# A change to a kernel

A Trainium2 kernel in Tile. Each change is traced through the code before it is run; then its result is given, and at the end why.

## The inputs

From the reference program:

~~~python
D_MODEL = 1024
BATCH = 1
SEQ = 512
DEPTH = 2
N_MIXERS = 2
PLE_DIM = 256
D_FF = 4 * D_MODEL
EPS = 1e-6
HG_KDIM = 128
HG_HEADS = D_MODEL // HG_KDIM
HG_VDIM = D_MODEL // HG_HEADS
HG_QK = HG_HEADS * HG_KDIM
HG_V = HG_HEADS * HG_VDIM
HG_CHUNK = 64
N_HGRN = (DEPTH + 1) // 2
MLA_HEADS = 16
MLA_Q_RANK = 384
MLA_KV_RANK = 256
MLA_NOPE = 128
MLA_ROPE = 64
MLA_V = 128
ROPE_BASE = 10000.0
Q_BLOCK = 128
N_MLA = DEPTH // 2
DEPTH_2 = 1
N_MEM = 256
MIX_WIDTH = D_MODEL
DA_WIDTH = MIX_WIDTH // 2
CV_WIDTH = MIX_WIDTH - DA_WIDTH
DA_HEADS = 4
DA_VDIM = DA_WIDTH // DA_HEADS
DA_QKDIM = DA_VDIM // 2
ROT_DIM = DA_QKDIM // 4
ROPE_THETA = 500000.0
CV_KERNEL = 31
X_HEADS = 4
X_HEAD_DIM = D_MODEL // X_HEADS
D_FF_2 = 2816
FFN_KERNEL = 3
Q_COLS = DA_HEADS * 2 * DA_QKDIM
K_COLS = DA_HEADS * 2 * DA_QKDIM
V_COLS = DA_HEADS * DA_VDIM
CV_COLS = 2 * CV_WIDTH
IN_COLS = Q_COLS + K_COLS + V_COLS + CV_COLS
_drawn_inputs = setup_inputs
def setup_inputs(seed=0):
    out = dict(first_inputs(seed))
    for name, value in second_inputs(seed + 1).items():
        if name != "x":
            out[name + "_2"] = value
    return out
def setup_inputs(seed=0):
    import zlib
    import numpy as np
    out = dict(_drawn_inputs(seed))
    spreads = {}
    factors = {'mla_q_norm': 7.23,
     'norm_mix_g_2': 8.0,
     'lam_q1_2': 8.0,
     'lam_k1_2': 8.0,
     'lam_q2_2': 8.0,
     'lam_k2_2': 8.0,
     'subln_g_2': 8.0,
     'cv_dw_b_2': 8.0,
     'cv_ln_g_2': 8.0,
     'cv_ln_b_2': 8.0,
     'norm_cross_g_2': 8.0,
     'norm_mem_g_2': 8.0,
     'norm_ffn_g_2': 8.0,
     'norm_final_g_2': 2.857}
    for name, (base, spread) in spreads.items():
        noise = np.random.default_rng([zlib.crc32(name.encode()), seed]).standard_normal(out[name].shape)
        drawn = base * np.exp(spread * noise) if base else spread * noise
        out[name] = __import__('jax').numpy.asarray(drawn.astype(out[name].dtype))
    for name, factor in factors.items():
        out[name] = (out[name] * factor).astype(out[name].dtype)
    return out
~~~

## The kernel

This version passes the check below. Parts that the changes do not touch are left out, as marked.

~~~python
from contextlib import ExitStack
import numpy as np
import concourse.bass as bass
import concourse.tile as tile
from concourse import mybir
from concourse._compat import with_exitstack
from concourse.masks import make_identity
F32 = mybir.dt.float32
F32R = mybir.dt.float32r
I32 = mybir.dt.int32
U8 = mybir.dt.uint8
AF = mybir.ActivationFunctionType
ALU = mybir.AluOpType
AX = mybir.AxisListType
MUL, ADD, SUB, MAX = ALU.mult, ALU.add, ALU.subtract, ALU.max
P = 128
S = 512
D = 1024
KT = D // P
NT = S // P
EPS = 1e-6
HALF = [slice(0, 256), slice(256, 512)]
FULL = slice(0, 512)
# ... lines 24 to 34 left out
def kernel_body(ctx: ExitStack, tc: tile.TileContext, I: dict, out: bass.AP, stop=None, dump=None):
    nc = tc.nc
    PSUM = bass.MemoryType.PSUM
    def pool(st, name, bufs=1, **kw):
        return st.enter_context(tc.tile_pool(name=name, bufs=bufs, **kw))
    const = pool(ctx, "const")
    wraw = pool(ctx, "wraw", 2)
    wsp = pool(ctx, "wsp", 6)
# ... lines 43 to 45 left out
    small = pool(ctx, "small", 4)
    banks = {}
    bank_st = [None]
    def psum_plan(**plan):
        if bank_st[0] is not None:
            bank_st[0].close()
        bank_st[0] = ExitStack()
        banks.clear()
        for name, bufs in plan.items():
            banks[name] = bank_st[0].enter_context(
                tc.tile_pool(name="ps_" + name, bufs=bufs, space=PSUM, reuse_waits="tile"))
    ctx.callback(lambda: bank_st[0].close())
    psum_plan(mm=6, st=2)
    def phase():
        st = ExitStack()
        return st
    def ppool(st, name, bufs=1, **kw):
        return st.enter_context(tc.tile_pool(name=name, bufs=bufs, reuse_waits="tile", **kw))
    act, dve, pe, dma = nc.scalar, nc.vector, nc.tensor, nc.sync
    def r32(ap):
        return ap.bitcast(F32)
    def bank(name="mm"):
        return banks[name].tile([P, 512], F32, tag=name, name=name)
    def sbank():
        return bank("st")
    def T(dtype=F32):
        return tmp.tile([P, 512], dtype, tag="t", name="t")
    def xtile(dtype=F32R):
        return xp.tile([P, 512], dtype, tag="x", name="x")
    ident = const.tile([P, P], F32, name="ident")
    make_identity(nc, ident)
    ones = const.tile([P, 2], F32, name="ones")
# ... lines 78 to 83 left out
        raw = const.tile([P, P], F32, tag="graw", name="graw", bufs=2)
# ... lines 85 to 88 left out
        ps = sbank()
# ... lines 90 to 101 left out
    def gcol(name, i):
        return gains[name][:, i:i + 1]
    def rsqrt_col(ms_ps, n, inv_d, tag="y"):
        ms = small.tile([P, n], F32, tag="ms", name="ms")
        dve.tensor_scalar(ms, ms_ps, inv_d, EPS, op0=MUL, op1=ADD)
        yi = small.tile([P, n], I32, tag="yi", name="yi")
        dve.tensor_scalar(yi, ms.bitcast(I32), -0.5, 0x5F1FFFF9, op0=MUL, op1=ADD)
        y = yi.bitcast(F32)
        for it, (c0, c1) in enumerate(RSQRT_STEPS):
            a = small.tile([P, n], F32, tag="nr_a", name="nr_a")
            dve.scalar_tensor_tensor(a, ms, c1, y, op0=MUL, op1=MUL)
            b = small.tile([P, n], F32, tag="nr_b", name="nr_b")
            dve.tensor_tensor(b, a, y, op=MUL)
            y2 = small.tile([P, n], F32, tag=tag if it else "nr_y", name="nr_y")
            dve.scalar_tensor_tensor(y2, b, c0, y, op0=ADD, op1=MUL)
            y = y2
        return y
# ... lines 119 to 122 left out
    def bcast(ps, c0, y, nt, y0=0):
        for i in range(nt):
            pe.matmul(ps[:, c0 + i * P:c0 + (i + 1) * P], lhsT=y[:, y0 + i:y0 + i + 1].to_broadcast([P, P]),
                      rhs=ident, start=True, stop=True)
    def sqacc(acc, src, first, sl, src_sl=None):
        s = src[:, sl if src_sl is None else src_sl]
        if first:
            act.activation(acc[:, sl], s, AF.Square)
        else:
            sq = T()
            act.activation(sq[:, sl], s, AF.Square)
            dve.tensor_tensor(acc[:, sl], acc[:, sl], sq[:, sl], op=ADD)
    def rstd_of(acc, sl, inv_d, tag="y"):
        t0, nt = sl.start // P, (sl.stop - sl.start) // P
        ps = sbank()
        col_sums(ps, 0, acc, t0, nt)
        return rsqrt_col(ps[:, :nt], nt, inv_d, tag)
    def wload(src, eng=None):
        raw = wraw.tile([P, 2048], F32, tag="raw", name="raw")
        shp = src.shape
        n = 1
        for s in shp[1:]:
            n *= s
        v = raw[:, :n]
        if len(shp) == 3:
            v = v.rearrange("p (a b) -> p a b", a=shp[1])
        elif len(shp) == 4:
            v = v.rearrange("p (a b c) -> p a b c", a=shp[1], b=shp[2])
        (eng or dma).dma_start(out=v, in_=src)
        return v
    def wsplit(src):
        a, b = src.shape[1], src.shape[2]
        hi = wsp.tile([P, 1024], F32R, tag="hi", name="hi")
        lo = wsp.tile([P, 1024], F32R, tag="lo", name="lo")
# ... lines 157 to 159 left out
        dve.tensor_tensor(lv, src, r32(hv), op=SUB)
# ... lines 161 to 163 left out
    def col_units(w, c0, ncols, cw=128):
        v = wview(w)
        kt = v.shape[1]
        per = 2048 // kt
        res = []
        for c in range(c0, c0 + ncols, per):
            n = min(per, c0 + ncols - c)
            raw = wload(v[:, :, c:c + n])
            for u in range(0, n, 1024 // kt):
                un = min(1024 // kt, n - u)
                res.append(wsplit(raw[:, :, u:u + un]))
        return res
    def mm3(ps, a, b, start, stop):
        m = pe.matmul(ps, lhsT=a[0], rhs=b[0], start=start, stop=False)
        pe.matmul(ps, lhsT=a[0], rhs=b[1], start=False, stop=False)
        pe.matmul(ps, lhsT=a[1], rhs=b[0], start=False, stop=stop)
        return m
    def ws(u, k, c=slice(0, 128)):
        return u[0][:, k, c], u[1][:, k, c]
    def xs(x, k, sl=FULL):
        return x[0][k][:, sl], x[1][k][:, sl]
    def split_act(dst, src, sl=FULL, scale=None):
        hi, lo = dst
        if scale is None:
            act.copy(hi[:, sl], src)
            dve.tensor_tensor(lo[:, sl], src, r32(hi[:, sl]), op=SUB)
        else:
            act.activation(hi[:, sl], src, AF.Copy, scale=scale)
            dve.scalar_tensor_tensor(lo[:, sl], src, scale, r32(hi[:, sl]), op0=MUL, op1=SUB)
# ... lines 193 to 202 left out
    def vtile(tag):
        return vec.tile([P, S], F32, tag=tag, name=tag, bufs=1 if tag == "bc" else 2)
    def done(tag, src, tiles=KT):
        if stop == tag:
            for i in range(tiles):
                dma.dma_start(out=out[i], in_=src[i])
            return True
        return False
    def bc_sbuf(acc, inv_d, dst, sl=FULL, scale=None):
        y = rstd_of(acc, sl, inv_d)
        nt = (sl.stop - sl.start) // P
        ps = sbank()
# ... lines 215 to 220 left out
        ps = sbank()
# ... lines 222 to 236 left out
            raw = wraw.tile([P, 2048], F32, tag="raw", name="raw")
# ... lines 238 to 243 left out
    with ExitStack() as st:
        xin = ppool(st, "xin", 4)
        xt = [xin.tile([P, D], F32, tag="xin", name="xin") for _ in range(NT)]
# ... lines 247 to 262 left out
        for t in range(NT):
            sq = xin.tile([P, D], F32, tag="sqx", name="sqx", bufs=1)
            act.activation(sq, xt[t], AF.Square, accum_out=ms0[:, t:t + 1])
        rs = rsqrt_col(ms0, NT, 1.0 / D)
    st = phase()
# ... lines 268 to 312 left out
    psum_plan(go=1, gu=2, ga=2, st=1, mm=2)
    def hg_v(pr):
        raw = wload(wview(hgw)[:, :, 3072 + pr * 256:3072 + (pr + 1) * 256])
# ... lines 316 to 328 left out
    def hg_proj(hd):
        us = hg_u.pop(hd) if hd in hg_u else hg_units(hd)
        res = []
# ... lines 332 to 356 left out
    def gla(hd):
# ... lines 358 to 431 left out
        sq = T()
# ... lines 433 to 436 left out
        ps = sbank()
        bcast(ps, 0, y, NT)
        yt = xtile(F32)
        dve.tensor_tensor(yt, og, ps, op=MUL)
# ... lines 441 to 460 left out
    xy = new_x()
# ... lines 462 to 464 left out
    psum_plan(mm=6, st=2)
    def sq_tile(sl):
        return T()
    def proj_post(w, x, gpost, i0, gpre, j0, mt, evac, pre):
        acc = vtile("acc")
        units = col_units(w, 0, 512)
        pss = [bank() for _ in range(4)]
# ... lines 472 to 477 left out
        units = col_units(w, 512, 512)
        acc2 = vtile("acc") if gpre is not None else None
        xn = None
        for sl in HALF:
# ... lines 482 to 487 left out
            if xn is None:
                xn = new_x()
# ... lines 490 to 493 left out
    def by_halves(units, x, n):
        pss = [bank() for _ in range(n)]
# ... lines 496 to 503 left out
    def mlp(i, x, acc_in, first_units, pre, mid=None):
        w1, w2 = I["w_mlp_in"][i], I["w_mlp_out"][i]
        w2v = wview(w2)
        with ExitStack() as st:
# ... lines 508 to 512 left out
            def make_u(c, n, ps):
# ... lines 514 to 517 left out
                hi, lo = xtile(), xtile()
# ... lines 519 to 522 left out
            def w1_step(c):
                units = first_units if c == 0 else col_units(w1, c * 512, 512)
                if c == 0:
                    pss = by_halves(units, x, 4)
# ... lines 527 to 535 left out
            def w2_units(c):
                res = []
# ... lines 538 to 541 left out
            def w2_step(c):
                units = w2_units(c)
# ... lines 544 to 560 left out
            units = w2_units(7)
            u = us.pop(7)
            acc = vtile("acc")
            xn = None
            for sl in HALF:
# ... lines 566 to 572 left out
                if xn is None:
                    xn = new_x()
                else:
                    units_g = col_units(I["w_ple_gate"][i], 0, 512)
                post_chain(m, acc, sl, "post_mlp_norm", i * 8, xn, None, 0, None)
            if done(f"mlp{i}", h):
                return None, None, None
            gpre, j0 = ("pre_mix_norm", 8) if i == 0 else ("norm_mix_g_2", 0)
            wg = I["w_ple_gate"][i]
            acc = vtile("acc")
            acc2 = vtile("acc")
            def gate(n, ps, sl, first):
                g = T()
                act.activation(g[:, sl], ps, AF.Sigmoid)
                dve.tensor_tensor(m[n][:, sl], g[:, sl], e[n][:, sl], op=MUL)
                sqacc(acc, m[n], first, sl)
            pss = by_halves(units_g, xn, 4)
            for n in range(4):
                gate(n, pss[n], FULL, n == 0)
            units = col_units(wg, 512, 512)
            x2 = None
            for sl in HALF:
                for n in range(4):
                    ps = bank()
                    for k in range(KT):
                        mm3(ps[:, 0:256], ws(units[n], k), xs(xn, k, sl), k == 0, k == KT - 1)
# ... lines 599 to 605 left out
    def ple_e(i, ep):
        wp = wview(I["w_ple_proj"][i])
        pin = wraw.tile([P, 2048], F32, tag="raw", name="raw")
        pv = pin[:, :1024].rearrange("p (t d) -> p t d", t=NT)
        dma.dma_start(out=pv, in_=I["p"][i, 0].rearrange("(t p) d -> p t d", p=P))
        px = ([], [])
        for k in range(2):
            ps = sbank()
            for t in range(NT):
                pe.transpose(ps[:, t * P:(t + 1) * P], pv[:, t, k * P:(k + 1) * P], ident)
            a, b = T(F32R), T(F32R)
            split_act((a, b), ps)
            px[0].append(a)
            px[1].append(b)
        raw = wload(wp)
        units = [wsplit(raw[:, :, q * 512:(q + 1) * 512]) for q in range(2)]
        e = []
        for n in range(KT):
            ps = bank()
            for k in range(2):
                mm3(ps, ws(units[n // 4], k, slice((n % 4) * P, (n % 4 + 1) * P)), xs(px, k), k == 0, k == 1)
            et = ep.tile([P, S], F32, tag="e", name="e")
            act.copy(et, ps)
            e.append(et)
        return e
    with ExitStack() as st:
        mp = ppool(st, "mp0", 8)
        mt = [mp.tile([P, S], F32, tag="m", name="m") for _ in range(KT)]
        x, acc, nxt = proj_post(I["hg_w_out"][0], xy, "post_mix_norm", 0, "pre_mlp_norm", 0, mt, evac_copy,
                                lambda: col_units(I["w_mlp_in"][0], 0, 512))
    if done("mix0", h):
        return
    def mla_in_units():
        wi = wview(I["mla_w_in"][0])
        raw = wload(wi[:, :, 384:640])
        units = [wsplit(raw[:, :, 0:128]), wsplit(raw[:, :, 128:256])]
        raw = wload(wi[:, :, 640:704])
        kr_hi = wsp.tile([P, 1024], F32R, tag="hi", name="hi").rearrange("p (a b) -> p a b", a=8)
        kr_lo = wsp.tile([P, 1024], F32R, tag="lo", name="lo").rearrange("p (a b) -> p a b", a=8)
        for c in (slice(0, 64), slice(64, 128)):
            act.copy(kr_hi[:, :, c], raw)
            dve.tensor_tensor(kr_lo[:, :, c], raw, r32(kr_hi[:, :, c]), op=SUB)
        units.append((kr_hi, kr_lo))
        units += col_units(I["mla_w_in"][0], 0, 384)
        return units
# ... lines 651 to 656 left out
    def trig(dst, ang, turn, sc):
        dve.tensor_scalar(sc, ang, 1.0 / TWO_PI, turn, op0=MUL, op1=ADD)
        dve.tensor_scalar(sc, sc, MAGIC, None, op0=ADD)
        dve.tensor_scalar(sc, sc, -MAGIC, None, op0=ADD)
        dve.scalar_tensor_tensor(dst, sc, -C1, ang, op0=MUL, op1=ADD)
        dve.scalar_tensor_tensor(dst, sc, -C2, dst, op0=MUL, op1=ADD)
        dve.scalar_tensor_tensor(dst, sc, -C3, dst, op0=MUL, op1=ADD)
        if turn:
            dve.tensor_scalar(dst, dst, turn * TWO_PI, None, op0=ADD)
        dve.tensor_scalar(dst, dst, PI_LO, -PI_LO, op0=ALU.min, op1=MAX)
        act.activation(dst, dst, AF.Sin)
    trig_st = phase()
    trigp = ppool(trig_st, "trigp")
    tabs = {}
    def mla_tables():
        cosT = trigp.tile([P, S], F32, name="cosT")
        sinT = trigp.tile([P, S], F32, name="sinT")
        posi = T(I32)
        nc.gpsimd.dma_start(out=posi, in_=I["positions"][0:1, :].to_broadcast([P, S]))
        ang = T()
        dve.tensor_copy(ang, posi)
        dve.tensor_scalar(ang, ang, ctab[:, 0:1], None, op0=MUL)
        sc = T()
        trig(cosT, ang, 0.25, sc)
        sc = T()
# ... lines 682 to 684 left out
    x, acc, units = mlp(0, x, acc, nxt, mla_in_units, mla_tables)
    if x is None:
        return
    if done("ple0", h):
        return
    hsave = ctx.enter_context(tc.tile_pool(name="hsave", bufs=1, space=bass.MemoryType.DRAM)).tile(
        [KT, P, S], F32, name="hsave")
    for f in range(KT):
        nc.gpsimd.dma_start(out=hsave[f], in_=h[f])
    h_st[0].close()
    stA = phase()
    op_ = ppool(stA, "oTp", 16, side="right")
    oT = []
    st = phase()
    tp = ppool(st, "tp", 4)
    pq = ppool(st, "pq", 3)
    cosT, sinT = tabs["cos"], tabs["sin"]
    bc = vtile("bc")
    def rope(t, sl=FULL):
        sw = T()
        for j in range(4):
            o = j ^ 1
            act.copy(sw[32 * j:32 * j + 32, sl], t[32 * o:32 * o + 32, :])
        r = T()
        dve.tensor_tensor(r[:, sl], t, cosT[:, sl], op=MUL)
        dve.tensor_tensor(sw[:, sl], sw[:, sl], sinT[:, sl], op=MUL)
        dve.tensor_tensor(r[:, sl], r[:, sl], sw[:, sl], op=ADD)
        return r
    krh, krl = xtile(), xtile()
    ckv, cq = new_x(2), new_x(3)
    def lat_norm(tiles, dst, gname, width, sl):
        acc = vtile("acc")
        for j, t in enumerate(tiles):
            sqacc(acc, t, j == 0, sl)
        y = rstd_of(acc, sl, 1.0 / width)
        ps = sbank()
        bcast(ps, 0, y, 2)
        for j, t in enumerate(tiles):
            dve.tensor_tensor(t[:, sl], t[:, sl], ps[:, 0:256], op=MUL)
            split_act((dst[0][j], dst[1][j]), t[:, sl], sl, gcol(gname, j))
    for sl in HALF:
        lat = []
        for a in range(0, 6, 2):
            pss = [bank(), bank()]
            for k in range(KT):
                for c in range(2):
                    mm3(pss[c][:, 0:256], ws(units[a + c], k), xs(x, k, sl), k == 0, k == KT - 1)
            if a == 0:
                bc_sbuf(acc, 1.0 / D, bc, sl)
            for c in range(2):
                t = (tp.tile([P, S], F32, tag="pt", name="lat") if a + c < 4
                     else pq.tile([P, S], F32, tag="p", name="lat"))
                dve.tensor_tensor(t[:, sl], pss[c][:, 0:256], bc[:, sl], op=MUL)
# ... lines 738 to 742 left out
        split_act((krh, krl), kr[:, sl], sl)
    wuq = wview(I["mla_w_uq"][0]).rearrange("p k (g h c) -> p g k h c", h=2, c=192)
    wukv = wview(I["mla_w_ukv"][0])
    SCALE = 192.0 ** -0.5
    heads = {}
    def wsplit4(src):
        a, b, c = src.shape[1:]
        n = a * b * c
        hi = wsp.tile([P, 1024], F32R, tag="hi", name="hi")
        lo = wsp.tile([P, 1024], F32R, tag="lo", name="lo")
        hv = hi[:, :n].rearrange("p (a b c) -> p a b c", a=a, b=b)
        lv = lo[:, :n].rearrange("p (a b c) -> p a b c", a=a, b=b)
        act.copy(hv, src)
        dve.tensor_tensor(lv, src, r32(hv), op=SUB)
        return hv, lv
    def evac_split(ps, alloc=None):
        a, b = xtile(), xtile()
        split_act((a, b), ps)
        return a, b
    def mla_prep(g):
        raw = wraw.tile([P, 2048], F32, tag="raw", name="raw")
        rv = raw[:, :1152].rearrange("p (k h c) -> p k h c", k=3, h=2)
        dma.dma_start(out=raw[:, :1152].rearrange("p (k n) -> p k n", k=3),
                      in_=wview(I["mla_w_uq"][0])[:, :, g * 384:(g + 1) * 384])
        un = wsplit4(rv[:, :, :, 0:128])
        ur = wsplit4(rv[:, :, :, 128:192])
        raw2 = wload(wukv[:, :, g * 512:(g + 1) * 512])
        uk = wsplit(raw2)
        qst, vs = [], []
        def rope_part():
            ps = sbank()
            for k in range(3):
                mm3(ps, (ur[0][:, k].rearrange("p h c -> p (h c)"), ur[1][:, k].rearrange("p h c -> p (h c)")),
                    xs(cq, k), k == 0, k == 2)
            qr = rope(ps)
            for j in range(2):
                own, oth = slice(64 * j, 64 * j + 64), slice(64 - 64 * j, 128 - 64 * j)
                q = xtile()
                act.copy(q[own, :], qr[own, :])
                dve.tensor_tensor(q[oth, :], qr[own, :], r32(q[own, :]), op=SUB)
                qst.append(q)
        def v_part():
            for b in range(2):
                ps = sbank()
                for tt in range(2):
                    t = 2 * b + tt
                    for k in range(2):
                        hv = uk[0][:, k].rearrange("p (h c) -> p h c", h=2)[:, :, 128:256]
                        lv = uk[1][:, k].rearrange("p (h c) -> p h c", h=2)[:, :, 128:256]
                        mm3(ps[:, tt * 256:(tt + 1) * 256].rearrange("p (h c) -> p h c", h=2),
                            xs(ckv, k, slice(t * P, (t + 1) * P)), (hv, lv), k == 0, k == 1)
                vs.append(evac_split(ps))
        def head_part(j):
            ps = sbank()
            for k in range(2):
                mm3(ps, ws(uk, k, slice(j * 256, j * 256 + 128)), xs(ckv, k), k == 0, k == 1)
            kn = evac_split(ps)
            ps = sbank()
            for k in range(3):
                mm3(ps, (un[0][:, k, j], un[1][:, k, j]), xs(cq, k), k == 0, k == 2)
# ... lines 803 to 805 left out
    psum_plan(st=2, sc=3, pt=2, o=1)
    def mla_attn(hd):
        qn, qs, kn, vs = heads.pop(hd)
        j = hd % 2
        o_ps = bank("o")
        for hf in range(2):
            hi = tp.tile([P, 4, 256], F32R, tag="pt", name="pt")
            lo = tp.tile([P, 4, 256], F32R, tag="pt", name="pt")
            for qq in range(2):
                qb = 2 * hf + qq
                c = slice(qb * P, (qb + 1) * P)
                ps = bank("sc")
                mm3(ps, (qn[0][:, c], qn[1][:, c]), kn, True, False)
                pe.matmul(ps, lhsT=qs[:, c], rhs=krh, start=False, stop=False)
                pe.matmul(ps, lhsT=qs[:, c], rhs=krl, start=False, stop=True)
                mx = small.tile([P, 1], F32, tag="mx", name="mx")
                dve.tensor_reduce(mx, ps, axis=AX.X, op=MAX)
                nb = small.tile([P, 1], F32, tag="nb", name="nb")
                dve.tensor_scalar(nb, mx, -SCALE, None, op0=MUL)
                p_ = pq.tile([P, S], F32, tag="p", name="p")
                sm = small.tile([P, 1], F32, tag="sm", name="sm")
                act.activation(p_, ps, AF.Exp, bias=nb, scale=SCALE, accum_out=sm)
                rc = small.tile([P, 1], F32, tag="rc", name="rc")
                dve.reciprocal(rc, sm)
                dve.tensor_scalar(p_, p_, rc, None, op0=MUL)
                pt = bank("pt")
                for kt in range(4):
                    pe.transpose(pt[:, kt * P:(kt + 1) * P], p_[:, kt * P:(kt + 1) * P], ident)
                ptv = pt.rearrange("p (k q) -> p k q", k=4)
                qc = slice(qq * P, (qq + 1) * P)
                act.copy(hi[:, :, qc], ptv)
                dve.tensor_tensor(lo[:, :, qc], ptv, r32(hi[:, :, qc]), op=SUB)
            for kt in range(4):
                vo = (kt % 2) * 256 + j * P
                v = vs[kt // 2]
                mm3(o_ps[:, HALF[hf]], (v[0][:, vo:vo + P], v[1][:, vo:vo + P]), (hi[:, kt, :], lo[:, kt, :]),
                    kt == 0, kt == 3)
        o = op_.tile([P, S], F32, tag="oT", name="oT")
        act.copy(o, o_ps)
# ... lines 845 to 861 left out
    st.close()
    trig_st.close()
    if done("mlao", oT, 16):
        stA.close()
        return
    psum_plan(mm=6, st=2)
    wov = wview(I["mla_w_o"][0])
    st = phase()
    mp = ppool(st, "mp1", 8)
    mt = [mp.tile([P, S], F32, tag="m", name="m") for _ in range(KT)]
    xo = new_x()
    for k in range(8):
        split_act((xo[0][k], xo[1][k]), oT[k])
    for c in range(4):
        raw = wload(wov[:, 0:8, c * 256:(c + 1) * 256])
        for n in range(2):
            u = wsplit(raw[:, :, n * P:(n + 1) * P])
            ps = bank()
            for k in range(8):
                mm3(ps, ws(u, k), xs(xo, k), k == 0, k == 7)
            act.copy(mt[2 * c + n], ps)
    xo = new_x()
    for k in range(8):
        split_act((xo[0][k], xo[1][k]), oT[8 + k])
    stA.close()
    open_h()
    for f in range(KT):
        nc.gpsimd.dma_start(out=h[f], in_=hsave[f])
    def evac_add(dst, ps, n, sl):
        dve.tensor_tensor(dst[:, sl], dst[:, sl], ps, op=ADD)
    x, acc, nxt = proj_post(I["mla_w_o"][0][1024:2048], xo, "post_mix_norm", 8, "pre_mlp_norm", 8, mt, evac_add,
                            lambda: col_units(I["w_mlp_in"][1], 0, 512))
    st.close()
    if done("mix1", h):
        return
    w2iv = wview(I["w_in_2"][0])
    def u_units(jj):
        res = []
        for base in (1536, 2048):
            raw = wload(w2iv[:, :, base + jj * 256:base + (jj + 1) * 256])
            res.append([wsplit(raw[:, :, n * P:(n + 1) * P]) for n in range(2)])
        return [res[0][0], res[1][0], res[0][1], res[1][1]]
    x, acc, units = mlp(1, x, acc, nxt, lambda: u_units(0))
    if x is None:
# ... lines 906 to 916 stand in the diff
    lamv = msk.tile([P, 4, 64], F32, name="lamv")
    for j, n in enumerate(("lam_q1_2", "lam_k1_2", "lam_q2_2", "lam_k2_2")):
        nc.gpsimd.dma_start(out=lamv[:, j, :], in_=I[n][0:1, :].to_broadcast([P, 64]))
    lpair = lamv.rearrange("p (a b) d -> p a b d", b=2)
    dve.tensor_tensor(lpair[:, :, 0, :], lpair[:, :, 0, :], lpair[:, :, 1, :], op=MUL)
    lsum2 = small.tile([P, 2], F32, tag="lsum2", name="lsum2")
    dve.tensor_reduce(lsum2, lpair[:, :, 0, :], axis=AX.X, op=ADD)
    act.activation(lsum2, lsum2, AF.Exp)
    lam = msk.tile([P, 1], F32, name="lam")
    LAM_INIT = 0.8 - 0.6
    dve.tensor_scalar(lam, lsum2[:, 0:1], lsum2[:, 1:2], LAM_INIT, op0=SUB, op1=ADD)
    gsub = msk.tile([P, 1], F32, name="gsub")
    dve.tensor_scalar(gsub, gains["subln_g_2"], 1.0 - LAM_INIT, None, op0=MUL)
    posi = small.tile([P, NT], I32, tag="posi", name="posi")
    nc.gpsimd.dma_start(out=posi, in_=I["positions_2"][0].rearrange("(t p) -> p t", p=P))
    posf = small.tile([P, NT], F32, tag="posf", name="posf")
    dve.tensor_copy(posf, posi)
    ang2 = msk.tile([P, NT, 8], F32, name="ang2")
    cos2 = msk.tile([P, NT, 8], F32, name="cos2")
    sin2 = msk.tile([P, NT, 8], F32, name="sin2")
    scr2 = msk.tile([P, NT, 8], F32, name="scr2")
    for t in range(NT):
        dve.tensor_scalar(ang2[:, t, :], ctab[:, 4:12], posf[:, t:t + 1], None, op0=MUL)
    trig(cos2, ang2, 0.25, scr2)
    trig(sin2, ang2, 0.0, scr2)
    neg = msk.tile([P, P], F32, name="neg")
    nc.gpsimd.memset(neg, 0.0)
# ... lines 944 to 946 left out
    conv = []
    cw = gains["cv_dw_w_2"]
    def gate_conv(j, ps1, ps2):
        t1 = pp.tile([P, S], F32, tag="p", name="t1")
        dve.tensor_tensor(t1, ps1, bc, op=MUL)
        t2 = pp.tile([P, S], F32, tag="p", name="t2")
        dve.tensor_tensor(t2, ps2, bc, op=MUL)
        act.activation(t2, t2, AF.Sigmoid)
        c = cp.tile([P, S + 30], F32, tag="c", name="c")
        nc.gpsimd.memset(c[:, 0:30], 0.0)
        dve.tensor_tensor(c[:, 30:], t1, t2, op=MUL)
        cpad.append(c)
    def conv_taps(j, k0, k1):
        c = cpad[j]
        if k0 == 0:
            conv.append(cvp.tile([P, S], F32, tag="cv", name="cv"))
            act.activation(conv[j], c[:, 0:S], AF.Identity, scale=cw[:, j:j + 1], bias=gcol("cv_dw_b_2", j))
            k0 = 1
        for k in range(k0, k1):
            dve.scalar_tensor_tensor(conv[j], c[:, k:k + S], cw[:, 4 * k + j:4 * k + j + 1], conv[j], op0=MUL, op1=ADD)
    for jj in range(2):
        pss = by_halves(units if jj == 0 else u_units(jj), x, 4)
        for n in range(2):
            gate_conv(2 * jj + n, pss[2 * n], pss[2 * n + 1])
    def tok_proj(c0):
        pss = [bank() for _ in range(NT)]
        for q in range(2):
            raw = wload(w2iv[:, 4 * q:4 * q + 4, c0:c0 + 512])
            for uu in range(2):
                u = wsplit(raw[:, 2 * uu:2 * uu + 2, :])
                for kk in range(2):
                    k = 4 * q + 2 * uu + kk
# ... lines 979 to 988 stand in the diff
            cb = cos2[:, t:t + 1, :].to_broadcast([P, 8, 8])
            sb = sin2[:, t:t + 1, :].to_broadcast([P, 8, 8])
            r = [sp2.tile([P, 8, 8], F32, tag=f"r{n}", name=f"r{n}") for n in range(4)]
            g = nc.gpsimd
            g.tensor_tensor(r[0], t1, cb, op=MUL)
            g.tensor_tensor(r[1], t2, sb, op=MUL)
            g.tensor_tensor(r[2], t2, cb, op=MUL)
# ... lines 996 to 1024 stand in the diff
            rc = small.tile([P, 2], F32, tag="rc2", name="rc2")
            sm = small.tile([P, 2], F32, tag="sm2", name="sm2")
# ... lines 1027 to 1033 stand in the diff
                dve.tensor_reduce(mx, ps[:, :n], axis=AX.X, op=MAX)
                nb = small.tile([P, 1], F32, tag="nb", name="nb")
                dve.tensor_scalar(nb, mx, -0.125, None, op0=MUL)
                p_ = pp.tile([P, S], F32, tag="p", name="p")
                act.activation(p_[:, :n], ps[:, :n], AF.Exp, bias=nb, scale=0.125, accum_out=sm[:, c:c + 1])
                ps_.append(p_)
            dve.reciprocal(rc, sm)
            dve.tensor_tensor(rc[:, 1:2], rc[:, 1:2], lam, op=MUL)
# ... lines 1042 to 1062 stand in the diff
        act.activation(og, o, AF.Copy, scale=gsub)
        y = rstd_of(sq, FULL, 1.0 / 128)
# ... lines 1065 to 1155 stand in the diff
    def mxs(k, sl):
        o = 256 * (k % 2)
        return mx_[0][k // 2][:, o + sl.start:o + sl.stop], mx_[1][k // 2][:, o + sl.start:o + sl.stop]
    def kvtile():
        return kvp.tile([P, S], F32R, tag="kv", name="kv")
    for hh in range(4):
        us = col_units(I["w_ckv_2"][0], hh * 256, 256)
        ps = bank()
        for e in range(2):
            for k in range(KT):
                mm3(ps[:, HALF[e]], ws(us[e], k), mxs(k, HALF[0]), k == 0, k == KT - 1)
        t = T()
        dve.tensor_tensor(t.rearrange("p (e m) -> p e m", e=2), ps.rearrange("p (e m) -> p e m", e=2),
                          mbc[:, 0:256].rearrange("p (e m) -> p e m", e=1).to_broadcast([P, 2, 256]), op=MUL)
        a, b = kvtile(), kvtile()
        split_act((a, b), t)
        mk.append((a, b))
    wckv = wview(I["w_ckv_2"][0])
    for c in range(2):
        pss = [bank(), bank()]
        for q in range(2):
            raw = wload(wckv[:, 4 * q:4 * q + 4, 1024 + c * 512:1024 + (c + 1) * 512])
            for uu in range(2):
                u = wsplit(raw[:, 2 * uu:2 * uu + 2, :])
                for kk in range(2):
                    k = 4 * q + 2 * uu + kk
# ... lines 1182 to 1195 stand in the diff
        for k in range(KT):
            for n in range(4):
                mm3(pss[n], ws(units[n], k), xs(x, k), k == 0, k == KT - 1)
        if q == 0:
            bc = vtile("bc")
            bc_sbuf(acc, 1.0 / D, bc)
# ... lines 1202 to 1212 stand in the diff
        os_ = [bank(), bank()]
        for hf in range(2):
            ps = sbank()
            for qq in range(2):
                c = slice((2 * hf + qq) * P, (2 * hf + qq + 1) * P)
                for e in range(2):
                    mm3(ps[:, HALF[qq]], xs(qx, 2 * hh + e, c), (mk[hh][0][:, HALF[e]], mk[hh][1][:, HALF[e]]),
                        e == 0, e == 1)
            mx = small.tile([P, 2], F32, tag="mx2", name="mx2")
            dve.tensor_reduce(mx, ps.rearrange("p (q m) -> p q m", q=2), axis=AX.X, op=MAX)
            nb = small.tile([P, 2], F32, tag="nb2", name="nb2")
            dve.tensor_scalar(nb, mx, -1.0 / 16, None, op0=MUL)
            sm = small.tile([P, 2], F32, tag="sm2", name="sm2")
            p_ = pp.tile([P, S], F32, tag="p", name="p")
            for qq in range(2):
                act.activation(p_[:, HALF[qq]], ps[:, HALF[qq]], AF.Exp, bias=nb[:, qq:qq + 1], scale=1.0 / 16,
                               accum_out=sm[:, qq:qq + 1])
            rc = small.tile([P, 2], F32, tag="rc2", name="rc2")
            dve.reciprocal(rc, sm)
            for qq in range(2):
                dve.tensor_scalar(p_[:, HALF[qq]], p_[:, HALF[qq]], rc[:, qq:qq + 1], None, op0=MUL)
            pt = bank()
            for qq in range(2):
                for m_ in range(2):
                    pe.transpose(pt[:, m_ * 256 + qq * P:m_ * 256 + (qq + 1) * P],
                                 p_[:, qq * 256 + m_ * P:qq * 256 + (m_ + 1) * P], ident)
            a, b = T(F32R), T(F32R)
            split_act((a, b), pt)
            for e in range(2):
                for m_ in range(2):
                    v = mv[2 * (hh // 2) + m_]
                    o = (hh % 2) * 256 + e * P
# ... lines 1245 to 1259 stand in the diff
    fp = ppool(st, "fp", 6)
    bc = vtile("bc")
    fw = [gains["ffn_tap0"], gains["ffn_tap1"], gains["ffn_tap2"]]
    wupv = wview(I["w_up_2"][0])
    wdv = wview(I["w_down_2"][0])
    zs = {}
    def ffn_conv(ch, ps):
        u = fp.tile([P, S + 2], F32, tag="u", name="u")
        nc.gpsimd.memset(u[:, 0:2], 0.0)
        dve.tensor_tensor(u[:, 2:], ps, bc, op=MUL)
        y = T()
        act.activation(y, u[:, 2:], AF.Copy, scale=fw[2][:, ch:ch + 1])
        for k in (1, 0):
            dve.scalar_tensor_tensor(y, u[:, k:k + S], fw[k][:, ch:ch + 1], y, op0=MUL, op1=ADD)
        return y
    def up_tile(j, pa, pb):
        a = ffn_conv(j, pa)
        act.activation(a, a, AF.Silu)
        b = ffn_conv(22 + j, pb)
        dve.tensor_tensor(a, a, b, op=MUL)
        hi, lo = xtile(), xtile()
        split_act((hi, lo), a)
        zs[j] = (hi, lo)
    def up_step(jj):
        us = []
        for base in (0, 2816):
            raw = wload(wupv[:, :, base + jj * 256:base + (jj + 1) * 256])
            us.append([wsplit(raw[:, :, n * P:(n + 1) * P]) for n in range(2)])
        if jj == 0:
            pss = [[bank() for _ in range(2)] for _ in range(2)]
            for k in range(KT):
                for n in range(2):
                    for ab in range(2):
                        mm3(pss[n][ab], ws(us[ab][n], k), xs(x, k), k == 0, k == KT - 1)
            bc_sbuf(acc, 1.0 / D, bc)
            for n in range(2):
                up_tile(n, *pss[n])
            return
        for n in range(2):
            ps = []
            for ab in range(2):
                b = bank()
                for k in range(KT):
                    mm3(b, ws(us[ab][n], k), xs(x, k), k == 0, k == KT - 1)
                ps.append(b)
            up_tile(2 * jj + n, *ps)
    def down_units(g, nk):
        cols = 1024 // nk
        res = []
        for q in range(512 * nk * 2 // 2048):
            w = 2048 // nk
            raw = wload(wdv[:, 4 * g:4 * g + nk, q * w:(q + 1) * w])
            res += [wsplit(raw[:, :, u * cols:(u + 1) * cols]) for u in range(2)]
        return res, cols // P
    def down_step(g, nk):
        units, per = down_units(g, nk)
        z = ([zs[4 * g + k][0] for k in range(nk)], [zs[4 * g + k][1] for k in range(nk)])
        for n in range(KT):
            ps = bank()
            for k in range(nk):
                mm3(ps, ws(units[n // per], k, slice((n % per) * P, (n % per + 1) * P)), xs(z, k), k == 0, k == nk - 1)
            dve.tensor_tensor(h[n], h[n], ps, op=ADD)
# ... lines 1322 to 1325 left out
    units, per = down_units(5, 2)
    z = ([zs[20][0], zs[21][0]], [zs[20][1], zs[21][1]])
    acc = vtile("acc")
    st.close()
    st = phase()
    outp = ppool(st, "outp", 4)
    for sl in HALF:
        for n in range(KT):
            ps = bank()
            for k in range(2):
                mm3(ps[:, 0:256], ws(units[n // per], k, slice((n % per) * P, (n % per + 1) * P)), xs(z, k, sl),
                    k == 0, k == 1)
            dve.tensor_tensor(h[n][:, sl], h[n][:, sl], ps[:, 0:256], op=ADD)
            sqacc(acc, h[n], n == 0, sl)
            act.activation(h[n][:, sl], h[n][:, sl], AF.Copy, scale=gcol("norm_final_g_2", n))
        y = rstd_of(acc, sl, 1.0 / D, tag="yf")
        for i in range(2):
            t = sl.start // P + i
            ot = outp.tile([P, D], F32, tag="o", name="o")
            for q in range(2):
                ps = bank()
                for f in range(4):
                    pe.transpose(ps[:, f * P:(f + 1) * P], h[4 * q + f][:, t * P:(t + 1) * P], ident)
                act.activation(ot[:, q * 512:(q + 1) * 512], ps, AF.Copy, scale=y[:, i:i + 1])
            dma.dma_start(out=out[0, t * P:(t + 1) * P, :], in_=ot)
    st.close()
_IN_ORDER = [
    "x", "p", "positions", "pre_mix_norm", "post_mix_norm", "pre_mlp_norm", "post_mlp_norm", "w_mlp_in", "w_mlp_out",
    "w_ple_proj", "w_ple_gate", "ple_norm", "hg_lb_logits", "hg_w_in", "hg_o_norm", "hg_w_out", "mla_w_in",
    "mla_q_norm", "mla_w_uq", "mla_kv_norm", "mla_w_ukv", "mla_w_o", "mem_2", "positions_2", "norm_mix_g_2", "w_in_2",
    "lam_q1_2", "lam_k1_2", "lam_q2_2", "lam_k2_2", "subln_g_2", "cv_dw_w_2", "cv_dw_b_2", "cv_ln_g_2", "cv_ln_b_2",
    "w_out_2", "norm_cross_g_2", "norm_mem_g_2", "w_cq_2", "w_ckv_2", "w_co_2", "norm_ffn_g_2", "w_up_2",
    "ffn_dw_w_2", "w_down_2", "norm_final_g_2",
]
_OUTS = [((1, S, D), "float32")]
# ... lines 1361 to 1374 left out
~~~

## The check

Each version is built for the chip and then run in the instruction-level simulator with its race detector on. The run must end, and the outputs must be finite and agree with the reference within bounds. A version can fail by a data race, a semaphore race, a deadlock, NaN or inf, wrong values, a read of memory that it has not written, or a refusal by the build. The simulator fills memory that was never written with NaN and refuses most reads of bytes that still belong to an earlier tile. Tile gives a tile its slot at its first write; tiles of one tag take their slots in the order in which the code first writes them, while other ready work may be reordered; a deadlock over slots is found when the kernel is built. The race detector takes semaphore waits and drains, with what follows from them, as order. Queue order serves between TensorE's matmuls and transposes, except in the row-tile case below; on another engine it does not order a compute instruction's write after an earlier compute instruction's read, whatever the distance. It also counts as data races, when nothing orders them, two engines on one PSUM bank and 32-partition quadrant, reads included; two matmuls from different row tiles of one tiling mode into one bank and quadrant; and two Pool instructions in which different Q7 cores both read or both write the same 16 partitions, the cores being counted from each operand's start partition. A wait on an engine's compute instruction covers its earlier compute instructions. Most reads of SBUF or PSUM bytes last written under another tensor's name are refused, padding included.

## Change 1, to the kernel above

~~~diff
--- before.py
+++ after.py
@@ -906,11 +906,13 @@
         return
     if done("ple1", h):
         return
+    stc = phase()
+    kvp = ppool(stc, "kvp", 8)
     st = phase()
     cp = ppool(st, "cp", 4)
     cvp = ppool(st, "cvp", 4)
-    pp = ppool(st, "pp", 6)
-    sp2 = ppool(st, "sp2", 4)
+    pp = ppool(st, "pp", 3)
+    sp2 = ppool(st, "sp2", 2)
     msk = ppool(st, "msk", 1)
     bc = vtile("bc")
     rs = bc_sbuf(acc, 1.0 / D, bc)
@@ -979,10 +981,12 @@
                     for t in range(NT):
                         mm3(pss[t], xs(x, k, slice(t * P, (t + 1) * P)), ws(u, kk, FULL), k == 0, k == KT - 1)
         return pss
-    def roped(pss):
-        toks = []
+    xs0 = x[0] + x[1]
+    xs1 = [xtile() for _ in range(16)]
+    toks = [r32(t) for t in xs1[0:4]]
+    def roped(pss, dst):
         for t in range(NT):
-            q = pp.tile([P, S], F32, tag="p", name="q")
+            q = toks[t]
             act.activation(q, pss[t], AF.Copy, scale=rs[:, t:t + 1])
             qv = q.rearrange("p (c d) -> p c d", d=64)
             t1, t2 = qv[:, :, 0:8], qv[:, :, 8:16]
@@ -996,29 +1000,22 @@
             g.tensor_tensor(r[3], t1, sb, op=MUL)
             g.tensor_tensor(t1, r[0], r[1], op=SUB)
             g.tensor_tensor(t2, r[2], r[3], op=ADD)
-            toks.append(q)
-        res = []
         for j in range(4):
             ps = bank()
             for t in range(NT):
                 pe.transpose(ps[:, t * P:(t + 1) * P], toks[t][:, j * P:(j + 1) * P], ident)
-            o = xtile(F32)
-            act.copy(o, ps)
-            res.append(o)
-        return res
-    kTt = roped(tok_proj(512))
-    qTt = roped(tok_proj(0))
-    conv_taps(0, 0, 31)
+            act.copy(r32(dst[j]), ps)
+        return [r32(t) for t in dst]
+    kTt = roped(tok_proj(512), xs1[4:8])
+    qTt = roped(tok_proj(0), xs1[8:12])
     vps = tok_proj(1024)
-    vtok = []
+    vtok = [r32(t) for t in xs1[12:16]]
     for t in range(NT):
-        a, b = xtile(), xtile()
-        split_act((a, b), vps[t], FULL, rs[:, t:t + 1])
-        vtok.append((a, b))
+        act.activation(vtok[t], vps[t], AF.Copy, scale=rs[:, t:t + 1])
+    psum_plan(s=2, at=1, o=1, mm=2, st=2)
     xy = ([], [])
     def diff_head(j):
-        AT = {0: (bank(), 0), 1: (bank(), 0), 2: (bank(), 0)}
-        AT[3] = (AT[1][0], 384)
+        at = toks
         for i in range(NT):
             n = (i + 1) * P
             qb = slice(i * P, n)
@@ -1027,7 +1024,7 @@
             ps_ = []
             for c in range(2):
                 rr = slice(64 * c, 64 * c + 64)
-                ps = sbank()
+                ps = bank("s")
                 pe.matmul(ps[:, :n], lhsT=qTt[j][rr, qb], rhs=kTt[j][rr, :n], start=True, stop=True)
                 dve.tensor_tensor(ps[:, qb], ps[:, qb], neg, op=ADD)
                 mx = small.tile([P, 1], F32, tag="mx", name="mx")
@@ -1042,21 +1039,15 @@
             dve.tensor_scalar(ps_[1][:, :n], ps_[1][:, :n], rc[:, 1:2], None, op0=MUL)
             a = ps_[0]
             dve.scalar_tensor_tensor(a[:, :n], a[:, :n], rc[:, 0:1], ps_[1][:, :n], op0=MUL, op1=SUB)
+            b = bank("at")
             for kb in range(i + 1):
-                b, o = AT[kb]
-                o += (i - kb) * P
-                pe.transpose(b[:, o:o + P], a[:, kb * P:(kb + 1) * P], ident)
-        at = []
-        for b, w in ((AT[0][0], 512), (AT[1][0], 512), (AT[2][0], 256)):
-            hi, lo = xtile(), xtile()
-            split_act((hi[:, :w], lo[:, :w]), b[:, :w], slice(0, w))
-            at.append((hi, lo))
-        at.append(at[1])
-        o = bank()
+                pe.transpose(b[:, kb * P:(kb + 1) * P], a[:, kb * P:(kb + 1) * P], ident)
+            for kb in range(i + 1):
+                act.copy(at[kb][:, qb], b[:, kb * P:(kb + 1) * P])
+        o = bank("o")
         for kb in range(4):
-            w, off = S - kb * P, AT[kb][1]
-            mm3(o[:, kb * P:S], (vtok[kb][0][:, j * P:(j + 1) * P], vtok[kb][1][:, j * P:(j + 1) * P]),
-                (at[kb][0][:, off:off + w], at[kb][1][:, off:off + w]), kb == 0, kb == 3)
+            pe.matmul(o[:, kb * P:S], lhsT=vtok[kb][:, j * P:(j + 1) * P], rhs=at[kb][:, kb * P:S], start=(kb == 0),
+                      stop=(kb == 3))
         sq = T()
         act.activation(sq, o, AF.Square)
         og = T()
@@ -1065,91 +1056,22 @@
         ps = sbank()
         bcast(ps, 0, y, NT)
         dve.tensor_tensor(og, og, ps, op=MUL)
-        a, b = xtile(), xtile()
+        a, b = xs1[4 + j], xs1[8 + j]
         split_act((a, b), og)
         xy[0].append(a)
         xy[1].append(b)
     for j in range(4):
         diff_head(j)
-        if j < 3:
-            conv_taps(j + 1, 0, 31)
-    def tile_sums(tiles):
-        ps = sbank()
-        for t in range(NT):
-            for j, c in enumerate(tiles):
-                pe.matmul(ps[:, t:t + 1], lhsT=c[:, t * P:(t + 1) * P], rhs=ones[:, 0:1], start=(j == 0),
-                          stop=(j == len(tiles) - 1))
-        return ps
-    ps = tile_sums(conv)
-    mu = small.tile([P, NT], F32, tag="mu", name="mu")
-    dve.tensor_scalar(mu, ps[:, :NT], 1.0 / 512, None, op0=MUL)
-    ps = sbank()
-    bcast(ps, 0, mu, NT)
-    sqs = []
-    for j in range(4):
-        dve.tensor_tensor(conv[j], conv[j], ps, op=SUB)
-        sq = pp.tile([P, S], F32, tag="p", name="sq")
-        act.activation(sq, conv[j], AF.Square)
-        sqs.append(sq)
-    ps = tile_sums(sqs)
-    y = rsqrt_col(ps[:, :NT], NT, 1.0 / 512)
-    ps = sbank()
-    bcast(ps, 0, y, NT)
-    for j in range(4):
-        dve.tensor_tensor(conv[j], conv[j], ps, op=MUL)
-        act.activation(conv[j], conv[j], AF.Silu, scale=gcol("cv_ln_g_2", j), bias=gcol("cv_ln_b_2", j))
-        a, b = xtile(), xtile()
-        split_act((a, b), conv[j])
-        xy[0].append(a)
-        xy[1].append(b)
-    st.close()
-    if stop == "y2":
-        with ExitStack() as s9:
-            q9 = ppool(s9, "q9", 8)
-            yy = []
-            for k in range(8):
-                t = q9.tile([P, S], F32, tag="q9", name="q9")
-                dve.tensor_tensor(t, r32(xy[0][k]), r32(xy[1][k]), op=ADD)
-                yy.append(t)
-            done("y2", yy)
-        return
-    def proj_residual(w, xin, gname, kt_order=range(KT)):
-        acc = vtile("acc")
-        xn = ([], [])
-        for q in range(2):
-            units = col_units(w, q * 512, 512)
-            pss = [bank() for _ in range(4)]
-            for k in range(KT):
-                for n in range(4):
-                    mm3(pss[n], ws(units[n], k), xs(xin, k), k == 0, k == KT - 1)
-            for n in range(4):
-                f = 4 * q + n
-                dve.tensor_tensor(h[f], h[f], pss[n], op=ADD)
-                a, b = xtile(), xtile()
-                split_act((a, b), h[f], FULL, gcol(gname, f))
-                xn[0].append(a)
-                xn[1].append(b)
-                sqacc(acc, h[f], f == 0, FULL)
-        return xn, acc
-    stc = phase()
-    kvp = ppool(stc, "kvp", 16)
-    st = phase()
-    minp = ppool(st, "minp", 2)
     macc = vtile("acc")
-    min_ = []
-    for t in range(2):
-        m_ = minp.tile([P, D], F32, tag="min", name="min")
-        nc.gpsimd.dma_start(out=m_, in_=I["mem_2"][0, t * P:(t + 1) * P, :])
-        min_.append(m_)
-    mx_ = ([xtile() for _ in range(4)], [xtile() for _ in range(4)])
+    mraw = wload(I["mem_2"][0].rearrange("(t p) d -> p t d", p=P))
+    mx_ = (xs0[0:4], xs0[4:8])
     for f in range(KT):
         ps = sbank()
         for t in range(2):
-            pe.transpose(ps[:, t * P:(t + 1) * P], min_[t][:, f * P:(f + 1) * P], ident)
+            pe.transpose(ps[:, t * P:(t + 1) * P], mraw[:, t, f * P:(f + 1) * P], ident)
         o = HALF[f % 2]
         split_act((mx_[0][f // 2], mx_[1][f // 2]), ps[:, 0:256], o, gcol("norm_mem_g_2", f))
         sqacc(macc, ps, f == 0, HALF[0])
-    st.close()
     mbc = T()
     mrs = bc_sbuf(macc, 1.0 / D, mbc, HALF[0])
     mk, mv = [], []
@@ -1182,14 +1104,73 @@
                     for t in range(2):
                         mm3(pss[t], mxs(k, slice(t * P, (t + 1) * P)), ws(u, kk, FULL), k == 0, k == KT - 1)
         for t in range(2):
-            a, b = kvtile(), kvtile()
+            a, b = xs0[8 + len(mv)], xs0[12 + len(mv)]
             split_act((a, b), pss[t], FULL, mrs[:, t:t + 1])
             mv.append((a, b))
-    x, acc = proj_residual(I["w_out_2"][0], xy, "norm_cross_g_2")
+    for j in range(4):
+        conv_taps(j, 0, 31)
+    def tile_sums(tiles):
+        ps = sbank()
+        for t in range(NT):
+            for j, c in enumerate(tiles):
+                pe.matmul(ps[:, t:t + 1], lhsT=c[:, t * P:(t + 1) * P], rhs=ones[:, 0:1], start=(j == 0),
+                          stop=(j == len(tiles) - 1))
+        return ps
+    ps = tile_sums(conv)
+    mu = small.tile([P, NT], F32, tag="mu", name="mu")
+    dve.tensor_scalar(mu, ps[:, :NT], 1.0 / 512, None, op0=MUL)
+    ps = sbank()
+    bcast(ps, 0, mu, NT)
+    sqs = []
+    for j in range(4):
+        dve.tensor_tensor(conv[j], conv[j], ps, op=SUB)
+        sq = pp.tile([P, S], F32, tag="p", name="sq")
+        act.activation(sq, conv[j], AF.Square)
+        sqs.append(sq)
+    ps = tile_sums(sqs)
+    y = rsqrt_col(ps[:, :NT], NT, 1.0 / 512)
+    ps = sbank()
+    bcast(ps, 0, y, NT)
+    for j in range(4):
+        dve.tensor_tensor(conv[j], conv[j], ps, op=MUL)
+        act.activation(conv[j], conv[j], AF.Silu, scale=gcol("cv_ln_g_2", j), bias=gcol("cv_ln_b_2", j))
+        a, b = xs1[j], xs1[12 + j]
+        split_act((a, b), conv[j])
+        xy[0].append(a)
+        xy[1].append(b)
+    st.close()
+    psum_plan(mm=6, st=2)
+    if stop == "y2":
+        with ExitStack() as s9:
+            q9 = ppool(s9, "q9", 8)
+            yy = []
+            for k in range(8):
+                t = q9.tile([P, S], F32, tag="q9", name="q9")
+                dve.tensor_tensor(t, r32(xy[0][k]), r32(xy[1][k]), op=ADD)
+                yy.append(t)
+            done("y2", yy)
+        return
+    def proj_residual(w, xin, gname, xn):
+        acc = vtile("acc")
+        for q in range(2):
+            units = col_units(w, q * 512, 512)
+            pss = [bank() for _ in range(4)]
+            for k in range(KT):
+                for n in range(4):
+                    mm3(pss[n], ws(units[n], k), xs(xin, k), k == 0, k == KT - 1)
+            for n in range(4):
+                f = 4 * q + n
+                dve.tensor_tensor(h[f], h[f], pss[n], op=ADD)
+                split_act((xn[0][f], xn[1][f]), h[f], FULL, gcol(gname, f))
+                sqacc(acc, h[f], f == 0, FULL)
+        return acc
+    xnp = ppool(stc, "xnp", 8)
+    x = (xs0[0:8], [xnp.tile([P, S], F32R, tag="xn", name="xn") for _ in range(KT)])
+    acc = proj_residual(I["w_out_2"][0], xy, "norm_cross_g_2", x)
     if done("mix2", h):
         stc.close()
         return
-    qx = ([], [])
+    qx = (xs1[0:8], xs1[8:16])
     for q in range(2):
         units = col_units(I["w_cq_2"][0], q * 512, 512)
         pss = [bank() for _ in range(4)]
@@ -1202,11 +1183,8 @@
         for n in range(4):
             t = T()
             dve.tensor_tensor(t, pss[n], bc, op=MUL)
-            a, b = xtile(), xtile()
-            split_act((a, b), t)
-            qx[0].append(a)
-            qx[1].append(b)
-    xo = ([], [])
+            split_act((qx[0][4 * q + n], qx[1][4 * q + n]), t)
+    xo = x
     st = phase()
     pp = ppool(st, "pp2", 2)
     def cross_head(hh):
@@ -1245,15 +1223,13 @@
                     mm3(os_[e][:, HALF[hf]], (v[0][:, o:o + P], v[1][:, o:o + P]),
                         (a[:, HALF[m_]], b[:, HALF[m_]]), m_ == 0, m_ == 1)
         for e in range(2):
-            a, b = xtile(), xtile()
-            split_act((a, b), os_[e])
-            xo[0].append(a)
-            xo[1].append(b)
+            split_act((xo[0][2 * hh + e], xo[1][2 * hh + e]), os_[e])
     for hh in range(4):
         cross_head(hh)
     st.close()
+    x = (xs1[0:8], xs1[8:16])
+    acc = proj_residual(I["w_co_2"][0], xo, "norm_ffn_g_2", x)
     stc.close()
-    x, acc = proj_residual(I["w_co_2"][0], xo, "norm_ffn_g_2")
     if done("cross", h):
         return
     st = phase()
~~~

### Trace

**Step 1. Inventory, in diff order.**
- Hunk 1: `stc`/`kvp` (8 bufs) open before `st`; `pp` goes from 6 to 3 bufs, `sp2` from 4 to 2.
- Hunk 2: `xs0 = x[0] + x[1]`, sixteen tiles `xs1`, and `toks` as F32 views of `xs1[0:4]`.
- Hunk 3: `roped` writes its result to `dst` (`xs1[4:8]`, `xs1[8:12]`); `vtok` is F32 in `xs1[12:16]`; a `conv_taps` call goes; new `psum_plan(s=2, at=1, o=1, mm=2, st=2)`; `at = toks`.
- Hunks 4 and 5: scores go to bank `s`, transposes to `at`, and the output is a plain F32 matmul into `o`.
- Hunk 6: `xy` goes into `xs1[4+j]`, `xs1[8+j]`; LayerNorm and `proj_residual` move down; memory is loaded through `wload`; `mx_` takes `xs0[0:8]`.
- Hunk 7: `mv` goes into `xs0[8:16]`; all `conv_taps`, `tile_sums` and the norm stand here; `psum_plan(mm=6, st=2)`; `xnp` has 8 bufs.
- Hunks 8 and 9: `qx` is `xs1`, `xo` is `x`, the last `x` is `xs1`; `stc` closes after `w_co`.

**Step 2. Are there slots for `xs0` and `xs1` together?** The depth of `xp` is left out. `proj_post` makes `new_x()` in the first half while the second half still reads its input, so 32 tiles of tag `x` were already live at once. Sixteen of `xs0` plus sixteen of `xs1` are 32. First writes run in list order: `toks`, then `kTt`, `qTt`, `vtok`. No other `xtile()` is called until `up_tile`, by which time `xs0` is dead. No cycle here.

**Step 3. Is any reused x tile overwritten while needed?**
- `toks` is filled for K, transposed, filled again for Q, transposed, and then becomes `at`. For kb=0 the writes are columns 0:128, 128:256, 256:384 and 384:512. For kb=3 only 384:512 is written. The matmul reads `at[kb][:, kb * P:S]`, exactly the written part.
- `kTt[j]` and `qTt[j]` are read only in `diff_head(j)`, and the split into `xs1[4 + j]`, `xs1[8 + j]` stands at its end.
- `vtok` dies after j=3, before `xs1[12 + j]` is written.
- `mx_` overwrites `xs0[0:8]` after the last `tok_proj`. `len(mv)` runs 0, 1, 2, 3, so `mv` covers `xs0[8:12]` and `xs0[12:16]`.
- `w_out` reads `xs1` and writes `xs0[0:8]` and `xnp`; `w_co` reads those and writes `xs1`. Input and output never meet.

All these views belong to the same tiles, so Tile draws the orders.

**Step 4. PSUM.** 2+1+1+2+2 is 8 banks. `diff_head` alternates two `s` tiles; c=0 uses partitions 0:64 and c=1 uses 64:128, so the two matmuls are of different row tiles. Could they meet in one bank? Two live tiles never share one, and a slot is taken again only after the exp that read it, which follows its matmul. `at` at one buffer serializes transposes against copies. In `o`, kb=0 starts over all 512 columns and kb=1..3 add into sub-ranges; the Trainium skill's PSUM page has `first_mm` clear the bank's bits once, and the later writes accumulate. The `mk` loop needs one `mm` bank and the `mv` loop two. This suspicion closes on those counts.

**Step 5. Operands and dtypes.** `vtok` and `at` are both F32 in the new matmul, written by ScalarE through F32 views. Later hi/lo users of `xs1` get fresh writes through F32R tiles in `split_act`. GpSimd works on `toks` in SBUF only. `mraw` is `[P, 2, 1024]`, 2048 columns, which fits `raw`. `kvp` with 8 bufs meets four `mk` pairs, exactly 8 tiles.

**Step 6. `pp` at three buffers, user by user.**
- `gate_conv` takes `t1` and `t2`; both are released after the multiply into `c`. Two of three.
- `diff_head` takes two `p_` per i. For i=0, slots 0 and 1; for i=1, slot 2 and then one freed by the transposes or by the combining instruction of i=0. Progress continues to i=3.
- The norm loop remains:

`sq = pp.tile([P, S], F32, tag="p", name="sq")` / `act.activation(sq, conv[j], AF.Square)` / `sqs.append(sq)`

The loop runs j=0..3. j=0, 1 and 2 take the three slots, once `diff_head`'s tiles are released. j=3 needs a fourth. Who frees one? The only readers of `sqs` are in `ps = tile_sums(sqs)`, which stands after the loop.

**Step 7. Can those readers free a slot before j=3 writes?** `tile_sums` has t outside and j inside:

`for t in range(NT):` / `for j, c in enumerate(tiles):` / `pe.matmul(ps[:, t:t + 1], lhsT=c[:, t * P:(t + 1) * P], ...)`

The order is t=0: sqs[0], sqs[1], sqs[2], sqs[3]; then t=1: sqs[0] and so on. The last read of `sqs[0]` is at t=3, j=0, the thirteenth matmul. The fourth matmul already reads `sqs[3]`. So `sqs[3]`'s write waits for the release of one of `sqs[0..2]`, whose earliest release follows matmul 13, and matmul 13 stands behind matmul 4 on TensorE in the same PSUM tile, and matmul 4 waits for `sqs[3]`. That is a closed cycle.

Could a scheduler run matmuls 5, 9 and 13 before matmul 4? All write one PSUM tile, one bank, and same-bank TensorE writes are kept in their queue order. If they were moved ahead, each `start=(j == 0)` would clear the bank's bits, and matmul 4 would overwrite column 0's sum, which would give wrong values on a chip. Neither way passes, and the kept order gives the deadlock.

Is a slot supplied elsewhere? `pp` is rebound to `pp2` only after this block, and the tag here is `p` with three buffers. Before the change there were six, and four fitted. `tile_sums(conv)` does not meet this, since `cvp` has 4.

**Step 8. Remaining places.** `st` depth 2 suffices in the norm: one `bcast` tile is held while `tile_sums` takes the other. `sp2` with two buffers per tag holds r0..r3, of which each tag needs one within one t. Pool closing is last-in first-out: `st`, then `xnp` on `stc`, `pp2`, then `stc`. Space: `kvp` adds 16 KiB against 6 KiB from `pp` and 2 KiB from `sp2`, a growth of 8 KiB in this phase; the whole total cannot be formed, because the left-out pools hide it.

**Step 9. Weighing.** The x-tile reuse, the PSUM plan and the operands stand on the printed lines. The slot cycle of tag `p` in `pp` is certain: four `sqs` tiles must be live at once in three slots. It needs no data and no particular schedule, and such a cycle is found while the kernel is built, before any value is computed. A lack of space is only an unformed possibility and ranks below. The forecast is a deadlock at the fourth `sq`.

Verdict before the run: it deadlocks (chance of passing: 3 in 100).

### Result

The version deadlocked.

~~~text
DeadlockException: Deadlock detected!
Tile hi_17944 (needed by I-17946, InstTensorCopy from kernel.py::159) is waiting for a slot of tag 'hi' (without tag= or offset=, a tile's tag is its name) of pool 'wsp' (bufs=6); all of that tag's slots are held by hi_17792, hi_17796, hi_17802, hi_17806, hi_17934, hi_17938.
Tile sq_17706 (needed by I-17707, InstActivation from kernel.py::1128) is waiting for a slot of tag 'p' of pool 'pp' (bufs=3); all of that tag's slots are held by sq_17697, sq_17700, sq_17703.
Tile raw_18086 (needed by I-18087, InstDMACopy from kernel.py::151) is waiting for a slot of tag 'raw' (without tag= or offset=, a tile's tag is its name) of pool 'wraw' (bufs=2); all of that tag's slots are held by raw_17942, raw_18076.
If the tiles on a line above must be live at the same time, raise bufs= for their tag or give some of them another tag.
  line 1347, in kernel: with tile.TileContext(nc) as tc:
~~~

## Trying a fix

Steps 6 and 7 found this: `sq_17706` is the fourth square, waiting on tag `p` of `pp` (bufs=3), held by the other three. The `wsp` and `wraw` waits follow. A repair needs a fourth place; the dead `vtok` tiles supply all four without more SBUF.

~~~diff
--- before.py
+++ after.py
@@ -1125,5 +1125,5 @@
     for j in range(4):
         dve.tensor_tensor(conv[j], conv[j], ps, op=SUB)
-        sq = pp.tile([P, S], F32, tag="p", name="sq")
+        sq = vtok[j]
         act.activation(sq, conv[j], AF.Square)
         sqs.append(sq)
~~~

The four squares no longer ask for slots of tag `p`, so the cycle cannot form. `vtok[j]` is an F32 view of `xs1[12 + j]`, last read in `diff_head(3)`; the later split into that tile waits for `tile_sums(sqs)`. No space is added and `pp` stays at three. The remaining risk is a fault hidden behind the deadlock, such as the unformed space total or a wrong value in the other reused tiles, but the printed lines show none. Chance of passing: 84 in 100.

The patched version was refused by the build.

~~~text
DOES NOT COMPILE: [INTERNAL_ERROR] [NCC_INLA001] Unhandled exception with message: === BIR verification failed ===
Reason: Instruction output is consumed by FP32r matmult I-17810 but is not rounded to FP32r
Instruction: I-16067
Opcode: TensorCopy
Instruction Source: (TensorCopy: I-16067)Source Kernel "kernel:"File "kernel.py",line 1007
Output index: 0
Argument AP:
Access Pattern: [[512,128],[1,512]]
Offset: 0
Memory Location: {x_15886}@SB<0,122400>(128x2048)#Internal DebugInfo: <x_15886||[128, 512]>
[cut]
~~~

### A second try, on top of the first

The slot cycle of the first try is gone; a fault it hid shows. The message, cut at its end, says `I-16067` at line 1007, `act.copy(r32(dst[j]), ps)`, writes `x_15886` unrounded and that FP32r matmul `I-17810`, likely the first of `w_out`, consumes it. The `split_act` before `w_out` does rewrite that tile, but the refusal goes by the tile named, `x_15886`, and not by its last writer. Change 1 set this off by giving `toks`, K, Q and V the F32R tiles `xs1` through F32 views; all sixteen slip alike. A repair needs separate tiles for F32 and F32R at no loss of precision. Making `xs1` F32 and drawing `xy` from `xtile()` reuses the same slots; `qx` and the last `x` then take the dead F32R tiles of `xy`.

~~~diff
--- before.py
+++ after.py
@@ -983,6 +983,6 @@
         return pss
     xs0 = x[0] + x[1]
-    xs1 = [xtile() for _ in range(16)]
-    toks = [r32(t) for t in xs1[0:4]]
+    xs1 = [xtile(F32) for _ in range(16)]
+    toks = xs1[0:4]
     def roped(pss, dst):
         for t in range(NT):
@@ -1005,10 +1005,10 @@
             for t in range(NT):
                 pe.transpose(ps[:, t * P:(t + 1) * P], toks[t][:, j * P:(j + 1) * P], ident)
-            act.copy(r32(dst[j]), ps)
-        return [r32(t) for t in dst]
+            act.copy(dst[j], ps)
+        return dst
     kTt = roped(tok_proj(512), xs1[4:8])
     qTt = roped(tok_proj(0), xs1[8:12])
     vps = tok_proj(1024)
-    vtok = [r32(t) for t in xs1[12:16]]
+    vtok = xs1[12:16]
     for t in range(NT):
         act.activation(vtok[t], vps[t], AF.Copy, scale=rs[:, t:t + 1])
@@ -1057,5 +1057,5 @@
         bcast(ps, 0, y, NT)
         dve.tensor_tensor(og, og, ps, op=MUL)
-        a, b = xs1[4 + j], xs1[8 + j]
+        a, b = xtile(), xtile()
         split_act((a, b), og)
         xy[0].append(a)
@@ -1135,5 +1135,5 @@
         dve.tensor_tensor(conv[j], conv[j], ps, op=MUL)
         act.activation(conv[j], conv[j], AF.Silu, scale=gcol("cv_ln_g_2", j), bias=gcol("cv_ln_b_2", j))
-        a, b = xs1[j], xs1[12 + j]
+        a, b = xtile(), xtile()
         split_act((a, b), conv[j])
         xy[0].append(a)
@@ -1171,5 +1171,5 @@
         stc.close()
         return
-    qx = (xs1[0:8], xs1[8:16])
+    qx = xy
     for q in range(2):
         units = col_units(I["w_cq_2"][0], q * 512, 512)
@@ -1228,5 +1228,5 @@
         cross_head(hh)
     st.close()
-    x = (xs1[0:8], xs1[8:16])
+    x = xy
     acc = proj_residual(I["w_co_2"][0], xo, "norm_ffn_g_2", x)
     stc.close()
~~~

Each F32R tile is now written only by `split_act`. The count of live x tiles stays at 32: `diff_head(j)` ends its use of `kTt[j]` and `qTt[j]` before it asks for two, and the convolution's eight take the slots of `toks` and `vtok` after `tile_sums(sqs)`. `qx` and `x` overwrite `xy` only after its last read. No pool grows. A race or wrong value that the refused build concealed is the main risk left. Chance of passing: 82 in 100.

The patched version passed the check.

The passing run confirms the two patches together, simulated and not run on a chip; the first refusal showed the deadlock gone. The first patch removes the slot cycle. The second meets the build's test on the tile; in the refused version `split_act` had already rewritten that tile before the matmul, so no run shows that its values were wrong. The second patch gives up change 1's reuse of `xs1` for `xy`, `qx` and the last `x`. That 32 live tiles fit rests on the depth of `xp`, which is left out; the passing run bears it out. The seven later edits were not tested singly. "Each F32R tile is now written only by `split_act`" is false: `q = xtile()` is filled by `act.copy(q[own, :], qr[own, :])`; it holds for `xy`. The first try's "the printed lines show none" is false too: `act.copy(r32(dst[j]), ps)` and the later split into the same F32R tile are both printed.

## Why change 1 failed

The first rule is in the deadlock message: tiles of one tag that must be live at once need enough `bufs`. In the passing kernel the list of squares was protected by `pp` at 6, which covered its four. The message does not say that the waits in `wsp` and `wraw` follow from this one; the first patch, which changes only the squares, ended all three. Weights are loaded ahead for a projection whose `xy` waits on the norm.

The second rule comes from the build's refusal: an output consumed by an FP32r matmul must be rounded to FP32r. The refused write was not the last before that matmul, so a later rounded write to the same tile did not satisfy the test. Before the change, K and Q came from `xtile(F32)`, V went through `split_act`, and `xy` had tiles of its own, so none of these F32 writes shared a tile with an FP32r operand.

On a chip. The build stops while the instructions are being ordered, so no program exists and nothing reaches a chip.

The trace in hindsight. The forecast was right on the first failure, by the right cause; steps 6 and 7 decided it, and their counts hold.

Step 5 missed the second fault: it took the fresh writes through F32R in `split_act` as enough, while the earlier writes through F32 views went to the same tiles, and the build refused that. Step 9 repeats the error where it lets the operands stand.

One slip: step 1 says "Hunks 8 and 9: `qx` is `xs1`", but `qx = (xs1[0:8], xs1[8:16])` stands in hunk 7.

Step 2 rested on left-out lines, the depth of `xp` and the body of `new_x`. The refused version still held `xs0` and `xs1` together and met no deadlock, which bears it out. The patched version passed, so step 8's space doubt did not come true there; step 3's reuse of `xs1` for `xy` was never run for values, since the patch replaced it.

To carry over. When a change lowers the `bufs` of a pool, visit every remaining user of that tag, and where a loop collects tiles in a list that is read only afterwards, compare the list's length with the new `bufs` and find which read would free the first slot. When a change reuses a tile under another dtype, check all its writers against the matmuls that read it, not only the last writer.
